# A change to a kernel

A Trainium2 kernel in Tile. Each change is traced through the code before it is run; then its result is given, and at the end why.

## The inputs

From the reference program:

~~~python
D_MODEL = 1024
BATCH = 1
SEQ = 512
DEPTH = 1
CTX_LEN = 256
GRID_W = 64
HEAD_DIM = 128
N_Q_HEADS = D_MODEL // HEAD_DIM
N_KV_HEADS = N_Q_HEADS // 4
GQA_GROUP = N_Q_HEADS // N_KV_HEADS
ROPE_AXIS_DIM = HEAD_DIM // 2
ROPE_THETA = 10000.0
Q_BLOCK = 128
CONV_DIM = D_MODEL
CONV_WIDTH = 31
PEER_HEADS = 8
PEER_N_KEYS = 128
PEER_EXPERTS = PEER_N_KEYS * PEER_N_KEYS
PEER_TOPK = 16
PEER_KEY_DIM = 256
PEER_HALF = PEER_KEY_DIM // 2
PEER_CHUNK = 128
N_MOD = 6
EPS = 1e-6
Q_W = N_Q_HEADS * HEAD_DIM
KV_W = N_KV_HEADS * HEAD_DIM
IN_SPLITS = (Q_W, Q_W + KV_W, Q_W + 2 * KV_W, Q_W + 2 * KV_W + 2 * CONV_DIM, Q_W + 2 * KV_W + 2 * CONV_DIM + D_MODEL)
IN_W = IN_SPLITS[-1] + D_MODEL
DEPTH_2 = 2
CHUNK = 64
CONV_CH = 512
CONV_WIDTH_2 = 3
GLA_HEADS = 4
GLA_DK = 64
GLA_DV = 128
GLA_KW = GLA_HEADS * GLA_DK
GLA_VW = GLA_HEADS * GLA_DV
GATE_RANK = 16
GATE_NORMALIZER = 16.0
GATE_LOG_MIN = -1.0
MIX_WIDTH = CONV_CH + GLA_VW
D_FF = 2816
N_EXPERTS = 8
TOP_K = 2
def setup_inputs(seed=0):
    out = dict(first_inputs(seed))
    for name, value in second_inputs(seed + 1).items():
        if name != "x":
            out[name + "_2"] = value
    return out
def setup_inputs(seed=0):
    import zlib
    import numpy as np
    out = dict(_drawn_inputs(seed))
    spreads = {}
    factors = {'ctx': 3.351,
     'b_mod': 2.731,
     'q_norm_g': 8.0,
     'k_norm_g': 8.0,
     'conv_b': 7.305,
     'conv_ln_b': 8.0,
     'gk_b_2': 8.0,
     'gla_norm_w_2': 8.0}
    for name, (base, spread) in spreads.items():
        noise = np.random.default_rng([zlib.crc32(name.encode()), seed]).standard_normal(out[name].shape)
        drawn = base * np.exp(spread * noise) if base else spread * noise
        out[name] = __import__('jax').numpy.asarray(drawn.astype(out[name].dtype))
    for name, factor in factors.items():
        out[name] = (out[name] * factor).astype(out[name].dtype)
    return out
~~~

## The kernel

This version passes the check below. Parts that the changes do not touch are left out, as marked.

~~~python
import math
from contextlib import ExitStack
import numpy as np
import concourse.bacc as bacc
import concourse.bass as bass
import concourse.tile as tile
from concourse import mybir
from concourse.bass_utils import run_bass_kernel_spmd
F32 = mybir.dt.float32
F32R = mybir.dt.float32r
F16 = mybir.dt.float16
BF16 = mybir.dt.bfloat16
U32 = mybir.dt.uint32
I32 = mybir.dt.int32
AF = mybir.ActivationFunctionType
OP = mybir.AluOpType
AX = mybir.AxisListType
P = 128
D = 1024
KT = 8
T = 512
NT = 4
CTX = 256
EPS = 1e-6
HALVES = slice(0, T // 2), slice(T // 2, T)
# ... lines 26 to 31 stand in the diff
    def __init__(self, ctx, tc, I):
        self.tc, self.nc, self.I = tc, tc.nc, I
        self.sb = ctx.enter_context(tc.tile_pool(name="sb", bufs=1))
        self.pp = ctx.enter_context(tc.tile_pool(name="pp", bufs=8, space=bass.MemoryType.PSUM))
        self.bg = {}
        self.last = None
        self.after = []
        self.gp = self.gv = self.mp = None
        self.nraw = 3
        self.lows = [self.nc.vector]
        self.late = self.sb
        self.places = []
        self.dr = ctx.enter_context(tc.tile_pool(name="dr", bufs=1, space=bass.MemoryType.DRAM))
        self.n = 0
        nc, sb = self.nc, self.sb
        self.cst = sb.tile([P, 4 * P + 8], F32, name="cst")
        nc.sync.dma_start(self.cst, I["cst"])
        self.ident = self.cst[:, 0:P]
        self.rot = self.cst[:, P:2 * P]
        self.iota = self.cst[:, 2 * P:3 * P]
        self.mean = self.cst[:, 3 * P:4 * P]
        self.ones = self.cst[:, 4 * P:4 * P + 1]
    def name(self, s):
        self.n += 1
        return f"{s}_{self.n}"
    def slab(self, shape, dt=F32, name="slab"):
        return self.sb.tile(shape, dt, name=self.name(name), tag="slab", bufs=8)
    def tmp(self, shape, dt=F32, name="tmp", bufs=6):
        return self.sb.tile(shape, dt, name=self.name(name), tag="tmp", bufs=bufs)
    def small(self, shape, dt=F32, name="small", bufs=8):
        return self.sb.tile(shape, dt, name=self.name(name), tag="small", bufs=bufs)
    def ps(self, shape=(P, 512), name="ps"):
        return self.pp.tile(list(shape), F32, name=self.name(name), tag="ps", bufs=8)
    def phase(self, name):
        return self.tc.tile_pool(name=name, bufs=1)
    def background(self, queue, gen, rate, later=0):
        q = self.bg.setdefault(queue, [[], 0, 0])
        q[0].append(gen)
        q[1:] = rate, later
    def pump(self, queue, n=None):
        q = self.bg[queue]
        with self.tc.high_priority(offset=-q[2]):
            for _ in range(q[1] if n is None else n):
                while q[0]:
                    if next(q[0][0], self) is not self:
                        break
                    q[0].pop(0)
    def drain(self, queue):
        while self.bg[queue][0]:
            self.pump(queue, 1)
    def raw_tile(self):
        return self.gp.tile([P, 1024], F32, name=self.name("raw"), tag="raw", bufs=self.nraw)
    def raw(self, src):
        t = self.raw_tile()
        n = src.shape[1]
        self.last = self.nc.sync.dma_start(t[:, :n], src)
        return t[:, :n]
    def raw_at(self, src, i, c0, n=1024):
        t = self.raw_tile()
        self.last = self.nc.sync.dma_start(t[:, :n], src[bass.ds(i, 1), :, c0:c0 + n].rearrange("o p n -> p (o n)"))
        return t[:, :n]
    def split(self, src, low=F32R):
        h, l = (self.places.pop(0) if self.places else None) or (
            self.sb.tile([P, 1024 if d == F32R else 2048], d, name=self.name(s), tag=s, bufs=3)
            for s, d in (("wh", F32R), ("wl", low)))
        n = src.shape[1]
        h, l = h[:, :n], l[:, :n]
        self.nc.scalar.activation(h, src, AF.Copy)
        self.lows.append(self.lows.pop(0))
        self.lows[-1].tensor_sub(l, src, f32(h))
        return h, l
# ... lines 103 to 105 left out
    def cut(self, h, l, src):
        self.nc.scalar.activation(h, src, AF.Copy)
        self.nc.vector.tensor_sub(l, src, f32(h))
    def units(self, src, nu):
        ahead = None
        for u in range(nu):
# ... lines 112 to 114 left out
            ahead = w
        yield ahead
    def mm3(self, out, ah, al, bh, bl, start, stop):
        mm = self.nc.tensor.matmul
        mm(out, ah, bh, start=start, stop=False)
        mm(out, ah, bl, start=False, stop=False)
        mm(out, al, bh, start=False, stop=stop)
    def lin(self, out, w, xh, xl, nk=KT, tick=True):
        wh, wl = w
        for k in range(nk):
            s = slice(k * P, (k + 1) * P)
            self.mm3(out, wh[:, s], wl[:, s], xh[:, k], xl[:, k], k == 0, k == nk - 1)
            if tick and k == nk // 2 - 1:
                self.half()
        if tick:
            self.tick()
    def part(self, out, w, xh, xl, s):
        wh, wl = w
# ... lines 133 to 139 left out
        for _ in last(HALVES[0]):
            pass
        done = 0
        for i, _ in enumerate(last(HALVES[1])):
# ... lines 144 to 146 left out
        for _ in range(3 - done):
# ... lines 148 to 162 left out
    def tick(self):
        self.step()
        for q in self.bg:
            self.pump(q)
    def step(self):
        self.after = [g for g in self.after if next(g, self) is not self]
    def half(self):
# ... lines 170 to 187 left out
    def rsqrt(self, src, n, scale, eps, quiet=True):
        V, G = self.nc.vector, self.nc.gpsimd
# ... lines 190 to 193 left out
        for _ in range(3):
# ... lines 195 to 204 left out
    def rstd(self, src, nk, nt, scale, eps, quiet=True):
# ... lines 206 to 212 left out
    def squares(self, x, n, nk=KT):
        acc = self.tmp([P, 512], name="sqacc")
# ... lines 215 to 222 left out
    def rms(self, x, s, then):
# ... lines 224 to 232 left out
        st = self.rstd(lambda k: sq[k][:, 0], 4, n // P, 1.0 / D, EPS)
# ... lines 234 to 247 left out
    def over(self, cvec):
        b = self.gv.tile([P, D], F32, name=self.name("over"), tag="over", bufs=1)
        for h in range(2):
            p = self.ps()
            self.spread(p, cvec[:, 4 * h:4 * h + 4], 4)
            self.nc.scalar.activation(b[:, h * 512:(h + 1) * 512], p, AF.Copy)
        return b
    def gemv(self, src, f0, nf, over, out, bias):
        V = self.nc.vector
        b = over()
        for f in range(f0, f0 + nf):
            r = self.raw_tile()
            self.nc.sync.dma_start(r, src[f - f0])
            V.scalar_tensor_tensor(r, r, 1.0, b, OP.mult, OP.mult, accum_out=out[:, f:f + 1])
            if f % 4 == 3:
                s = slice(f - 3, f + 1)
                V.tensor_add(out[:, s], out[:, s], bias[:, s])
            yield
    def setup(self):
        nc, sb, I = self.nc, self.sb, self.I
# ... lines 268 to 275 left out
        self.halves = self.v("halves")
# ... lines 277 to 280 left out
    def v(self, key):
        a, n = VEC[key]
        return self.vec[:, a:a + n]
# ... lines 284 to 295 left out
def ending(N, W, xh, xl, add):
# ... lines 297 to 301 left out
    def last(s):
# ... lines 303 to 313 left out
def mixer1(N):
    nc, I, sb = N.nc, N.I, N.sb
    V, A, PE, G = nc.vector, nc.scalar, nc.tensor, nc.gpsimd
# ... lines 317 to 320 left out
    ph = es.enter_context(N.phase("conv"))
# ... lines 322 to 325 left out
    mods = sb.tile([P, 48], F32, name="mods")
# ... lines 327 to 340 left out
    def mod_multiplied(c):
        acc = [N.tmp([P, 512], name="modacc") for _ in range(2)]
# ... lines 343 to 363 left out
    acc = N.squares(x, T)
    mod(2)
    st = N.rstd(lambda k: acc, 1, NT, 1.0 / D, EPS, quiet=False)
    next(st)
    late = mod_multiplied(0)
# ... lines 369 to 384 left out
    def gemv(f0, f1):
        return N.gemv(I["w_mod2"][f0 - 16:f1 - 16], f0, f1 - f0, lambda: cb, mods, N.v("b_mod"))
    W = N.units(I["w_in"], 44)
# ... lines 388 to 390 left out
    waiting = [4]
# ... lines 392 to 421 left out
    def context():
        acc = N.squares(ctx_, CTX)
        yield
        yield
        st = N.rstd(lambda k: acc, 1, CTX // P, 1.0 / D, EPS)
# ... lines 427 to 449 left out
        for i, n, at, rope, h, l in items:
# ... lines 451 to 480 left out
    for t in range(6):
        ah, al, o = (hxh, hxl, t * P) if t < 4 else (hch, hcl, (t - 4) * P)
        pv = N.ps()
# ... lines 484 to 492 left out
    for h0, h1, slot in ((0, 2, 2), (2, 6, 4), (6, 8, 2)):
        ss = N.ps()
        items = []
        for h in range(h0, h1):
            pq = N.ps()
            N.lin(pq, next(W), hxh, hxl)
            i, at = slot + h - h0, 4 * (h - h0)
# ... lines 500 to 503 left out
    scale = float(np.float32(128 ** -0.5))
    bufr = N.slab([P, 3072], F32R, "attnr")
    pts = bufr.rearrange("p (a s t) -> p a s t", a=2, s=6)
    def scores(h, qt):
# ... lines 508 to 516 left out
        for i in range(2):
            A.activation(e[:, i * 384:(i + 1) * 384], sc[i][:, :384], AF.Exp, bias=m[:, 2:3], scale=scale,
                         accum_out=m[:, 3 + i:4 + i])
        V.tensor_add(m[:, 5:6], m[:, 3:4], m[:, 4:5])
        V.reciprocal(m[:, 6:7], m[:, 5:6])
        A.activation(e, e, AF.Copy, scale=m[:, 6:7])
        return h, qt, e
    def values(h, qt, e):
        for i in range(2):
            tp = N.ps()
            for s in range(3):
                ss = slice((3 * i + s) * P, (3 * i + s + 1) * P)
                PE.transpose(tp[:, s * P:(s + 1) * P], e[:, ss], N.ident)
            o = (slice(None), slice(3 * i, 3 * i + 3), slice(qt % 2 * P, qt % 2 * P + P))
            N.cut(pts[:, 0][o], pts[:, 1][o], tp[:, :384].rearrange("p (s t) -> p s t", s=3))
# ... lines 532 to 538 left out
    def attention():
        work = [(h, qt) for h in range(8) for qt in range(NT)]
        st, done = [], None
# ... lines 542 to 555 left out
    N.lows = [G, V]
# ... lines 557 to 566 left out
    def convnorm():
        mb = N.ps()
        PE.matmul(mb, N.mean, csum, start=True, stop=True)
# ... lines 570 to 580 left out
        st = N.rstd(lambda k: csum, 1, NT, 1.0 / D, EPS, quiet=False)
# ... lines 582 to 598 left out
    N.drain("conv")
    if norm:
        N.follow(delayed(delayed(norm)))
    N.lows = [V]
    N.background("gemv", gemv(24, 40), 1)
    Wa, Wc, Wo = N.units(I["w_attn_o"], 8), N.units(I["w_conv_o"], 8), N.units(I["w_out"], 8)
    ya = N.slab([P, 8, T], F32, "ya")
# ... lines 606 to 619 left out
    for c in range(8):
# ... lines 621 to 624 left out
        N.lin(pc, next(Wc), cvh, cvl)
        V.tensor_mul(t, t, pc)
        V.tensor_add(t, t, ya[:, c])
        N.cut(meh[:, c], mel[:, c], t)
    x = load_x(N)
    def add(c, p, s):
        V.scalar_tensor_tensor(x[:, c, s], p, mods[:, 16 + c:17 + c], x[:, c, s], OP.mult, OP.add)
    last = ending(N, Wo, meh, mel, add)
    N.drain("gemv")
    return x, mods, gemv(40, 48), last
def peer(N, x, mods, last, gem=()):
    nc, I, sb = N.nc, N.I, N.sb
    V, A, PE, G = nc.vector, nc.scalar, nc.tensor, nc.gpsimd
    NEXP = 128
    xd = N.dr.tile([P, KT, T], F32, name="xd")
    sm = sb.tile([P, 8], F32, name="sm2")
    V.scalar_tensor_tensor(sm, mods[:, 32:40], 1.0, N.v("norm2_g"), OP.add, OP.mult)
    hh, hl = N.slab([P, KT, T], F32R, "h2h"), N.slab([P, KT, T], F32R, "h2l")
    def norm(s):
        nc.sync.dma_start(xd[:, :, s], x[:, :, s])
        yield from N.rms(x, s, lambda s: N.modulate(x[:, :, s], sm, mods[:, 24:32], hh[:, :, s], hl[:, :, s]))
    N.settle()
    lead = N.seam(last, norm, (0, 4, 7))
    keys = N.slab([P, 16, P], F32, "keys")
    nc.sync.dma_start(keys.rearrange("p a n -> p (a n)"), I["peer_keys"])
    sc = [N.slab([P, 2, 16, P], F32, "psc") for _ in range(2)]
    tk = N.slab([P, 4096], F32, "tk")
    top = tk[:, 0:1024].rearrange("p (t a k) -> p t a k", t=4, a=16)
    idx = tk[:, 1024:2048].bitcast(U32).rearrange("p (t a k) -> p t a k", t=4, a=16)
    idf = tk[:, 2048:3072].rearrange("p (t a k) -> p t a k", t=4, a=16)
    cand = [tk[:, 3072 + 400 * i:3472 + 400 * i].rearrange("p (h c) -> p h c", h=8) for i in range(2)]
    rest = tk[:, 3872:4000]
    def top16(vals, ids, src, n, work):
        V.max(vals[:, 0:8], src)
        V.max_index(ids[:, 0:8], vals[:, 0:8], src)
        V.match_replace(work[:, :n], vals[:, 0:8], src, -3.0e38)
        V.max(vals[:, 8:16], work[:, :n])
        V.max_index(ids[:, 8:16], vals[:, 8:16], work[:, :n])
    def half_scores(a, q):
        yield
        p = N.ps()
        for t in range(NT):
            PE.matmul(p[:, t * P:(t + 1) * P], q[:, t * P:(t + 1) * P], keys[:, a], start=True, stop=True)
        for i in range(2):
            A.activation(sc[i][:, :, a], p[:, i * 256:(i + 1) * 256].rearrange("p (t n) -> p t n", t=2), AF.Copy)
        with N.tc.high_priority(offset=-150):
            for t in range(NT):
                top16(top[:, t, a], idx[:, t, a], sc[t // 2][:, t % 2, a], P, rest)
    W = N.units(I["peer_wq"], 16)
    first = lead(W, 3, hh, hl)
    for a in range(16):
        if a < len(first):
            pq = first[a]
        else:
            pq = N.ps()
            N.lin(pq, next(W), hh, hl)
        q = N.tmp([P, 512], name="pq")
        A.activation(q, pq, AF.Copy)
        N.follow(half_scores(a, q))
    pk = N.slab([P, 4096], F32, "pk")
# ... lines 685 to 752 stand in the diff
        def of(n):
            return wij[:, n, 8 * q:8 * q + 8].unsqueeze(2).to_broadcast(PAIRS)
        yield o
        V.tensor_tensor(w[3], key, of(3), OP.is_equal)
        V.tensor_tensor(w[0], w[3], of(0), OP.mult)
        yield
        V.tensor_tensor(w[1], w[3], of(1), OP.mult)
# ... lines 760 to 775 stand in the diff
                p = N.ps()
                for t in range(4):
# ... lines 778 to 858 stand in the diff
    return x, last
ALPHA = float(4.0 ** 0.25)
LN_EPS = 1e-5
NF = 22
def modulation(N, l):
    if not hasattr(N, "c2s"):
# ... lines 865 to 871 stand in the diff
    N.modulate(x, A, B, h, l)
    for k in range(KT):
        N.nc.gpsimd.tensor_scalar(x[:, k], x[:, k], C[:, k:k + 1], Dc[:, k:k + 1], OP.mult, OP.add)
def enter(N, x, last, m2):
    V = N.nc.vector
    c = columns(N, 3, "en")
    fg = N.v("final_norm_g")
    V.scalar_tensor_tensor(c[:, 0:8], m2[:, 8:16], 1.0, fg, OP.add, OP.mult)
    V.tensor_scalar(c[:, 8:16], fg, ALPHA, None, OP.mult)
# ... lines 881 to 884 left out
    return uh, ul, N.seam(last, lambda s: N.rms(x, s, then), (0, 3, 5))
def norm_fm(N, x, acc, s, then):
    V, A, PE, G = N.nc.vector, N.nc.scalar, N.nc.tensor, N.nc.gpsimd
    n = s.stop - s.start
    mb = N.ps()[:, :n]
    PE.matmul(mb, N.mean, acc[:, s], start=True, stop=True)
    sq = []
    for k in range(0, KT, 2):
# ... lines 893 to 896 left out
        G.tensor_add(t[:, 0], t[:, 0], t[:, 1])
        sq.append(t)
    yield
    st = N.ps()
    for i, t in enumerate(sq):
        for j in range(n // P):
            PE.matmul(st[:, j:j + 1], t[:, 0, j * P:(j + 1) * P], N.ones, start=i == 0 and j == 0, stop=i == 3,
                      skip_group_check=True)
    r = N.rsqrt(st[:, :n // P], n // P, 1.0 / D, LN_EPS)
# ... lines 906 to 911 left out
def residual(N, x, p, g1p, k, acc, s):
    N.nc.vector.scalar_tensor_tensor(x[:, k, s], p, g1p, x[:, k, s], OP.mult, OP.add)
    if k == 0:
        N.nc.gpsimd.tensor_scalar(acc[:, s], x[:, k, s], 1.0, 1.0, OP.mult, OP.mult)
    else:
        (N.nc.vector if k >= 6 else N.nc.gpsimd).tensor_add(acc[:, s], acc[:, s], x[:, k, s])
def mixer2(N, l, x, uh, ul, lead, m2):
    nc, I, sb = N.nc, N.I, N.sb
    V, A, PE, G = nc.vector, nc.scalar, nc.tensor, nc.gpsimd
    W = N.units(I[f"w_in{l}"], 25)
# ... lines 922 to 926 left out
    p, *pk = lead(W, 5, uh, ul)
    pk, pq = pk[:2], pk[2:]
    gl = N.tmp([P, 512], name="glow")
    A.activation(gl, p, AF.Copy)
    dec = sb.tile([P, 2, 8], F32, name=N.name("dec"), tag="dec", bufs=1)
    def gates():
        ps = [N.ps() for _ in range(2)]
        m = [N.tmp([P, 512], name="gm") for _ in range(2)]
        e = aux[:, 6:8]
        for j in range(2):
            b = N.v(f"gk_b{l}")[:, j:j + 1]
            PE.matmul(ps[j], N.gk2(l)[0:16, j * P:(j + 1) * P], gl[0:16], start=True, stop=True)
            V.tensor_scalar(m[j], ps[j], b, 0.0, OP.add, OP.min)
            A.activation(e[:, j], ps[j], AF.Abs, bias=b)
        A.activation(e, e, AF.Exp, scale=-1.0)
        A.activation(e, e, AF.Ln, bias=1.0)
# ... lines 943 to 963 left out
        for _ in range(3):
# ... lines 965 to 973 left out
    pv = [N.ps() for _ in range(NT)]
# ... lines 975 to 999 left out
    st = N.slab([P, 2, 8, 256], F32, "gst")
    scm = N.slab([P, 2, 4, 512], F32, "scm")
    on = scm[:, 1]
    def states():
        for c in range(8):
            for j in range(2):
                if c == 0:
                    G.memset(st[:, j, 0], 0.0)
                if c < 7:
                    p = N.ps()
                    PE.matmul(p[:, :256], kt[:, c // 2, j, c % 2], vt[:, c // 2, j * 256:(j + 1) * 256], start=True, stop=True)
                    V.scalar_tensor_tensor(st[:, j, c + 1], st[:, j, c], dec[:, j, c:c + 1], p[:, :256], OP.mult, OP.add)
            if c % 2:
                yield
    def scores():
        G.memset(scm[:, 0], 0.0)
        for t in range(NT):
            p = N.ps()
            ts = slice(t * P, (t + 1) * P)
            for h in range(4):
                PE.matmul(p[:, h * P:(h + 1) * P], kin[:, h // 2, ts], qin[:, h, ts], start=True, stop=True)
            V.copy_predicated(scm[:, 0, t], N.causal, p)
            yield
    def heads():
        for h in range(4):
            o = N.ps()
            for t in range(NT):
                ts = slice(t * P, (t + 1) * P)
                PE.matmul(o[:, ts], vt[:, t, h * P:(h + 1) * P], scm[:, 0, t, h * P:(h + 1) * P], start=t == 0, stop=True,
                          skip_group_check=True)
                for c in range(2):
                    cs = slice(t * P + c * 64, t * P + c * 64 + 64)
                    hs = slice(h % 2 * P, h % 2 * P + P)
                    PE.matmul(o[:, cs], st[:, h // 2, 2 * t + c, hs], qin[:, h, cs], start=False, stop=True,
# ... lines 1034 to 1043 left out
            N.cut(yh[:, 4 + h], yl[:, 4 + h], on[:, h])
            yield
    for h in range(4):
        p = N.ps()
        N.lin(p, next(W), uh, ul)
# ... lines 1049 to 1054 left out
    cw = N.v(f"conv_w{l}")
    N.background("pe_heads", heads(), 1)
    for c in range(4):
        pc = N.ps()
        N.lin(pc, next(W), uh, ul)
        cc = N.tmp([P, 512], name="cc")
        A.activation(cc, pc, AF.Copy)
        ph = N.ps()
        N.lin(ph, next(W), uh, ul)
        z = N.tmp([P, 512], name="z")
        V.tensor_mul(z, cc, ph)
        V.tensor_scalar(cc, z, cw[:, 3 * c + 2:3 * c + 3], 1.0, OP.mult, OP.mult)
        for j in (1, 0):
            s = 2 - j
            V.scalar_tensor_tensor(cc[:, s:], z[:, :T - s], cw[:, 3 * c + j:3 * c + j + 1], cc[:, s:], OP.mult, OP.add)
        pb = N.ps()
        N.lin(pb, next(W), uh, ul)
# ... lines 1072 to 1077 stand in the diff
    return acc, ending(N, N.units(I[f"w_out{l}"], 8), yh, yl,
                       lambda c, p, s: residual(N, x, p, g1p[:, c:c + 1], c, acc, s))
def next_input(N, x, acc, last, stages, g, b, sc, sh):
    V = N.nc.vector
    c = columns(N, 4, "ni")
    V.scalar_tensor_tensor(c[:, 0:8], sc, 1.0, g, OP.add, OP.mult)
    V.scalar_tensor_tensor(c[:, 8:16], sc, 1.0, b, OP.add, OP.mult)
    V.tensor_add(c[:, 8:16], c[:, 8:16], sh)
    V.tensor_scalar(c[:, 16:24], g, ALPHA, None, OP.mult)
# ... lines 1087 to 1090 left out
    return uh, ul, N.seam(last, lambda s: norm_fm(N, x, acc, s, then), stages)
def ffn(N, x, uh, ul, lead, m2):
    nc, I = N.nc, N.I
    V, A = nc.vector, nc.scalar
    Wg, Wu = N.units(I["ffn_gate"], NF), N.units(I["ffn_up"], NF)
    W = (next(w) for _ in range(NF) for w in (Wg, Wu))
    first = lead(W, 5, uh, ul)
    xd = N.dr.tile([P, KT * T], F32, name="xd2")
    nc.sync.dma_start(xd, x.rearrange("p k t -> p (k t)"))
    hh, hl = ([N.slab([P, 8, T], F32R, "ffh") for _ in range(3)] for _ in range(2))
    def product():
        if first:
            return first.pop(0)
        p = N.ps()
        N.lin(p, next(W), uh, ul)
        return p
    for f in range(NF):
# ... lines 1108 to 1110 left out
        h, l = hh[f // 8][:, f % 8], hl[f // 8][:, f % 8]
        V.tensor_mul(t, t, pu)
        N.cut(h, l, t)
# ... lines 1114 to 1117 left out
    acc = N.tmp([P, 512], name="xacc")
    def down(d, p, s, parts=range(3)):
        for i in parts:
            if (d, i) not in w:
                w[d, i] = N.split(N.raw(I["ffn_down"][d][:, i * 1024:min(NF * P, i * 1024 + 1024)]))
            wh, wl = w[d, i]
            for j in range(wh.shape[1] // P):
                f = 8 * i + j
                ws = slice(j * P, (j + 1) * P)
                N.mm3(p, wh[:, ws], wl[:, ws], hh[i][:, j, s], hl[i][:, j, s], f == 0, f == NF - 1)
            if f < NF - 1:
                yield
        if f == NF - 1:
            residual(N, x, p, g2p[:, d:d + 1], d, acc, s)
            yield
    w = {}
    for d in range(6):
        for _ in down(d, N.ps(), ALL):
            N.tick()
        w.clear()
    p6 = [N.ps()[:, :T // 2] for _ in HALVES]
    for p, s in zip(p6, HALVES):
        for _ in down(6, p, s, (0,)):
            pass
    N.tick()
    N.hold(0)
    def last(s):
# ... lines 1145 to 1152 left out
NE = 8
# ... lines 1154 to 1157 left out
def moe(N, x, acc, last, m2):
    nc, I, sb, tc = N.nc, N.I, N.sb, N.tc
    V, A, PE, G = nc.vector, nc.scalar, nc.tensor, nc.gpsimd
# ... lines 1161 to 1186 left out
    rows = N.slab([P, 4, D], F32, "rows")
    g2p = columns(N, 1, "g2p")
    V.tensor_scalar(g2p, m2[:, 40:48], 1.0, None, OP.add)
    for i, src in enumerate((g2p, N.v("ln2_g1"), N.v("ln2_b1"))):
# ... lines 1191 to 1196 left out
    def to_tokens(dst, src, ts=range(NT)):
# ... lines 1198 to 1204 left out
    at = [0]
# ... lines 1206 to 1228 left out
        early = 4 if s is HALVES[1] else 0
# ... lines 1230 to 1240 left out
    halves = [norm(s) for s in HALVES]
    N.seam(last, lambda s: halves[HALVES.index(s)], (0, 4, 7))
    for _ in range(3):
# ... lines 1244 to 1246 left out
    mx, ix, e12 = area(32), area(32, U32), area(32)
# ... lines 1248 to 1264 left out
    S, before = area(24).bitcast(F16), area(24).bitcast(F16)
# ... lines 1266 to 1269 left out
    sums = area(16).bitcast(F16)
    V.tensor_add(sums, before[:, 16:48], before[:, 0:32])
    pp = N.ps()
# ... lines 1273 to 1293 left out
    at32, over = (area(32).rearrange("p (t e) -> p t e", e=NE) for _ in range(2))
# ... lines 1295 to 1305 left out
    for src, dst in ((N.iota[:, 0:NE], byrank), (n, many)):
# ... lines 1307 to 1323 left out
    gr, gw = (area(8).rearrange("p (a t) -> p a t", a=2) for _ in range(2))
# ... lines 1325 to 1343 left out
    def gather(h):
        y = N.slab([P, NT, 2, 512], name="y")
        s = slice(h * 512, (h + 1) * 512)
        for t in range(NT):
            for i in range(2):
                G.indirect_dma_start(out=y[:, t, i], out_offset=None, in_=ybuf[h],
                                     in_offset=bass.IndirectOffsetOnAxis(ap=get[:, i, t:t + 1], axis=0))
            for i in range(2):
                V.scalar_tensor_tensor(xr[t][:, s], y[:, t, i], gw[:, i, t:t + 1], xr[t][:, s], OP.mult, OP.add)
# ... lines 1353 to 1356 left out
    for place, r in enumerate(order):
        e = nc.sync.value_load(ints[0:1, r:r + 1], min_val=0, max_val=NE - 1)
        nxt = rows_in(N, order[place + 1], xbuf) if place < NE - 1 else iter(())
        late = []
        def ahead(q):
# ... lines 1362 to 1388 left out
def rows_now(N, ut, row, iota):
    n = CAPS[0]
    V, PE = N.nc.vector, N.nc.tensor
    pick = []
# ... lines 1393 to 1442 left out
def more_rows(N, r, e, gu, down, rows, xe, ybuf, ahead, behind, late):
    nc = N.nc
    V, A, PE, G = nc.vector, nc.scalar, nc.tensor, nc.gpsimd
# ... lines 1446 to 1457 left out
        ps = [N.ps(), N.ps()]
# ... lines 1459 to 1482 left out
        ps = [N.ps(), N.ps()]
# ... lines 1484 to 1497 left out
def few_rows(N, r, e, gu, down, rows, xe, ybuf, ahead, behind, late):
    nc = N.nc
    V, A, PE = nc.vector, nc.scalar, nc.tensor
# ... lines 1501 to 1504 left out
    def turn(g, m):
        p = N.ps()
        for j in range(m):
            PE.transpose(p[:, j * P:(j + 1) * P], ht[:, g + j], N.ident)
        h = hs[g // 12]
        s = slice(g % 12, g % 12 + m)
        N.cut(h[:, 0, s], h[:, 1, s], p[:, 0:m * P].rearrange("p (j t) -> p j t", t=P))
    for f in range(0, NF, 2):
        ps = N.ps()
# ... lines 1514 to 1523 left out
        pv, tv = ps.rearrange("p (f u n) -> p f u n", f=2, u=2), t[:, 0:256].rearrange("p (f n) -> p f n", f=2)
# ... lines 1525 to 1546 left out
def dense_experts(N, trips, ud, wd, rows, xr):
    nc, tc, I = N.nc, N.tc, N.I
    V, A, PE, G = nc.vector, nc.scalar, nc.tensor, nc.gpsimd
# ... lines 1550 to 1608 left out
def tiles(w, order=None):
# ... lines 1610 to 1649 left out
def halves():
    c = np.zeros((P, 4), np.float32)
    for i in range(2):
        c[i * 64:(i + 1) * 64, i] = 1.0
        c[i * 64:(i + 1) * 64, 2 + i] = 0.125
    return c
def rope_table():
    rows = T // 64
    row = np.repeat(np.arange(rows, dtype=np.float32), 64)
    col = np.tile(np.arange(64, dtype=np.float32), rows)
    inv = (np.float32(10000.0) ** (-np.arange(0, 64, 2, dtype=np.float32) / np.float32(64))).astype(np.float32)
    out = np.zeros((P, 2, T), np.float32)
    for base, pos in ((0, row), (64, col)):
        ang = (pos[None, :] * inv[:, None]).astype(np.float32)
        for half in (0, 32):
            out[base + half:base + half + 32, 0] = np.cos(ang)
            out[base + half:base + half + 32, 1] = np.sin(ang)
    return out.reshape(P, 2 * T)
def pack(a):
    a = {k: np.asarray(v) for k, v in a.items()}
    out = {"cst": constants(), "rope": rope_table()}
    cc = np.stack([a["c"][0], a["c_ctx"]], axis=1)
# ... lines 1672 to 1677 left out
    vec["halves"] = halves()
    for l in range(2):
# ... lines 1680 to 1689 left out
        out[f"w_in{l}"] = tiles(np.concatenate(order + [pad], axis=1))
        out[f"w_v{l}"] = chunks(w[:, 2048:2560])
        out[f"w_out{l}"] = tiles(a["w_out_2"][l])
        out[f"ada_w{l}"] = np.ascontiguousarray(a["ada_w_2"][l].T).reshape(48, P, D)
# ... lines 1694 to 1697 left out
    out["moe_gu"] = np.stack(gu, axis=4).reshape(NE, NF, P, 2 * D)
# ... lines 1699 to 1704 left out
    out["gk_w2"] = np.ascontiguousarray(a["gk_w2_2"].transpose(1, 0, 2)).reshape(16, 512)
# ... lines 1706 to 1708 left out
    out["ffn_down"] = np.ascontiguousarray(wd).reshape(8, P, NF * P)
    out["vec"] = np.ascontiguousarray(np.concatenate([vec[k] for k, _ in VECS], axis=1))
# ... lines 1711 to 1713 left out
    out["w_mod2"] = np.ascontiguousarray(a["w_mod"][0][:, 2 * D:].T).reshape(32, P, D)
    order = []
    for c in range(8):
        order += [12 + c, 20 + c]
        if c == EARLY - 1:
            order += [8, 9, 10, 11, *range(8)]
    order += list(range(28, 44))
    out["w_in"] = tiles(a["w_in"][0], order)
    wv = a["w_in"][0][:, 1280:1536].reshape(KT, P, 256).transpose(1, 0, 2)
    out["w_in"][1 + EARLY] = np.ascontiguousarray(wv).reshape(P, 2048)
# ... lines 1724 to 1729 stand in the diff
        out[k] = tiles(a[k][0])
    return out
def build(tc, nc, I):
    with ExitStack() as ctx:
        N = Net(ctx, tc, I)
        N.setup()
        with tc.manual_schedule(engines={mybir.EngineType.PE}):
            with tc.tile_pool(name="early", bufs=1) as N.gp:
# ... lines 1738 to 1753 stand in the diff
            acc, last = mixer2(N, 1, x, *start, m1)
            late.close()
            N.gp = N.mp = ctx.enter_context(tc.tile_pool(name="moe", bufs=1))
            N.nraw = MOE_RAW
            moe(N, x, acc, last, m1)
def kernel(**inputs):
    arrays = pack(inputs)
    nc = bacc.Bacc("TRN2", target_bir_lowering=False, num_devices=1)
    I = {k: nc.dram_tensor(f"in_{k}_dram", a.shape, F32, kind="ExternalInput").ap() for k, a in arrays.items()}
    I["out"] = nc.dram_tensor("out_0_dram", (T, D), F32, kind="ExternalOutput").ap()
# ... lines 1764 to 1767 left out
~~~

## The check

Each version is built for the chip and then run in the instruction-level simulator with its race detector on. The run must end, and the outputs must be finite and agree with the reference within bounds. A version can fail by a data race, a semaphore race, a deadlock, NaN or inf, wrong values, a read of memory that it has not written, or a refusal by the build. The simulator fills memory that was never written with NaN and refuses most reads of bytes that still belong to an earlier tile. Tile gives a tile its slot at its first write; tiles of one tag take their slots in the order in which the code first writes them, while other ready work may be reordered; a deadlock over slots is found when the kernel is built.

## Change 1, to the kernel above

~~~diff
--- before.py
+++ after.py
@@ -26,6 +26,8 @@
 ALL = slice(0, T)
 CONVW = 31
 EARLY = 2
+DN = 384
+DT = DN // P
 def f32(ap):
     return ap.bitcast(F32)
 class Net:
@@ -685,68 +687,121 @@
     parts = [pk[:, i * 512:(i + 1) * 512].rearrange("p (t h k) -> p t h k", t=4, h=8) for i in range(8)]
     best, pos, posf, eid, ew, ei, ej, ix = parts
     pos, ix = pos.bitcast(U32), ix.bitcast(I32)
-    wij = N.slab([P, 4, T, 2], F16, "wij")
     AB = [(a, 16 // (a + 1)) for a in range(8)]
-    def choose():
-        V.tensor_copy(idf, idx)
-        i0 = idf.rearrange("p t (h c) k -> p t h c k", c=2)
-        V.tensor_scalar(i0[:, :, :, 0], i0[:, :, :, 0], 128.0, None, OP.mult)
-        for t in range(NT):
-            for src, dst in ((top, cand[0]), (idf, cand[1])):
-                s = src[:, t].rearrange("p (h c) k -> p h c k", c=2)
-                o = 0
-                for a, n in AB:
-                    V.tensor_tensor(dst[:, :, o:o + n], s[:, :, 0, a:a + 1].to_broadcast([P, 8, n]), s[:, :, 1, 0:n], OP.add)
-                    o += n
-                V.tensor_tensor(dst[:, :, o:o + 8], s[:, :, 0, 8:16], s[:, :, 1, 0:1].to_broadcast([P, 8, 8]), OP.add)
+    own = N.slab([P, 4, 1024], F32, "own")
+    ox, oy = own[:, 0], own[:, 1]
+    oid, ow, oact = own[:, 2, 0:P].bitcast(I32), own[:, 2, P:2 * P], own[:, 2, 2 * P:3 * P]
+    def choose(t):
+        V.tensor_copy(idf[:, t], idx[:, t])
+        i0 = idf[:, t].rearrange("p (h c) k -> p h c k", c=2)
+        V.tensor_scalar(i0[:, :, 0], i0[:, :, 0], 128.0, None, OP.mult)
+        for src, dst in ((top, cand[0]), (idf, cand[1])):
+            s = src[:, t].rearrange("p (h c) k -> p h c k", c=2)
+            o = 0
+            for a, n in AB:
+                V.tensor_tensor(dst[:, :, o:o + n], s[:, :, 0, a:a + 1].to_broadcast([P, 8, n]), s[:, :, 1, 0:n], OP.add)
+                o += n
+            V.tensor_tensor(dst[:, :, o:o + 8], s[:, :, 0, 8:16], s[:, :, 1, 0:1].to_broadcast([P, 8, 8]), OP.add)
+        yield
+        for h in range(8):
+            w = N.tmp([P, P], name="rest")
+            top16(best[:, t, h], pos[:, t, h], cand[0][:, h], 50, w)
             yield
-            for h in range(8):
-                w = N.tmp([P, P], name="rest")
-                top16(best[:, t, h], pos[:, t, h], cand[0][:, h], 50, w)
+        V.tensor_copy(posf[:, t], pos[:, t])
+        for h in range(8):
+            for k in range(0, 16, 8):
+                w = N.tmp([P, 512], name="pick")[:, :400].rearrange("p (k c) -> p k c", c=50)
+                V.tensor_tensor(w, N.iota[:, :50].unsqueeze(1).to_broadcast([P, 8, 50]),
+                                posf[:, t, h, k:k + 8].unsqueeze(2).to_broadcast([P, 8, 50]), OP.is_equal)
+                V.tensor_tensor(w, w, cand[1][:, h].unsqueeze(1).to_broadcast([P, 8, 50]), OP.mult)
+                V.tensor_reduce(eid[:, t, h, k:k + 8], w, AX.X, OP.add)
+            yield
+        b2, w2 = best[:, t], ew[:, t]
+        V.tensor_tensor(w2, b2, b2[:, :, 0:1].to_broadcast([P, 8, 16]), OP.subtract)
+        A.activation(w2, w2, AF.Exp)
+        z = N.tmp([P, 16], name="z")
+        V.tensor_reduce(z[:, 0:8], w2, AX.X, OP.add)
+        V.reciprocal(z[:, 8:16], z[:, 0:8])
+        V.tensor_tensor(w2, w2, z[:, 8:16].unsqueeze(2).to_broadcast([P, 8, 16]), OP.mult)
+        if t == DT:
+            V.tensor_copy(oid, eid[:, t].rearrange("p h k -> p (h k)"))
+            V.tensor_copy(ow, w2.rearrange("p h k -> p (h k)"))
+        yield
+    def halves():
+        d = slice(0, DT)
+        V.tensor_copy(ix[:, d], eid[:, d])
+        xi, xj = pos.bitcast(I32)[:, d], posf.bitcast(I32)[:, d]
+        V.tensor_scalar(xi, ix[:, d], 7, None, OP.arith_shift_right)
+        V.tensor_scalar(xj, ix[:, d], 127, None, OP.bitwise_and)
+        V.tensor_copy(ei[:, d], xi)
+        V.tensor_copy(ej[:, d], xj)
+        yield
+    def sparse():
+        one = ph.tile([P, P], F32R, name="one")
+        A.activation(one, N.ident, AF.Copy)
+        for h in range(2):
+            p = N.ps()
+            for k in range(4):
+                for i, part in enumerate((hh, hl)):
+                    PE.matmul(p[:, k * P:(k + 1) * P], part[:, 4 * h + k, DN:], one, start=i == 0, stop=i == 1)
+            A.activation(ox[:, h * 512:(h + 1) * 512], p, AF.Copy)
+        yield
+        def gather(n):
+            g = N.slab([P, 4, 1024], F32, "rows")
+            for j in range(4):
+                a = 4 * n + j
+                G.indirect_dma_start(out=g[:, j], out_offset=None, in_=I["peer_urows" if a < P else "peer_vrows"],
+                                     in_offset=bass.IndirectOffsetOnAxis(ap=oid[:, a % P:a % P + 1], axis=0))
+            return g
+        ahead = gather(0)
+        for n in range(P // 2):
+            g = ahead
+            if n < P // 2 - 1:
+                ahead = gather(n + 1)
+            for j in range(4):
+                a = 4 * n + j
+                if a < P:
+                    V.scalar_tensor_tensor(g[:, j], g[:, j], 1.0, ox, OP.mult, OP.mult, accum_out=oact[:, a:a + 1])
+                elif a == P:
+                    V.tensor_scalar(oy, g[:, j], oact[:, 0:1], None, OP.mult)
+                else:
+                    V.scalar_tensor_tensor(oy, g[:, j], oact[:, a - P:a - P + 1], oy, OP.mult, OP.add)
+                if a == P - 1:
+                    A.activation(oact, oact, AF.Gelu)
+                    V.tensor_mul(oact, oact, ow)
                 yield
-            V.tensor_copy(posf[:, t], pos[:, t])
-            for h in range(8):
-                for k in range(16):
-                    w = N.tmp([P, P], name="pick")
-                    V.scalar_tensor_tensor(w[:, :50], N.iota[:, :50], posf[:, t, h, k:k + 1], cand[1][:, h], OP.is_equal,
-                                           OP.mult, accum_out=eid[:, t, h, k:k + 1])
-                yield
-        b2, w2 = best.rearrange("p t h k -> p (t h) k"), ew.rearrange("p t h k -> p (t h) k")
-        V.tensor_tensor(w2, b2, b2[:, :, 0:1].to_broadcast([P, 32, 16]), OP.subtract)
-        A.activation(w2, w2, AF.Exp)
-        z = N.tmp([P, 64], name="z")
-        V.tensor_reduce(z[:, 0:32], w2, AX.X, OP.add)
-        V.reciprocal(z[:, 32:64], z[:, 0:32])
-        V.tensor_tensor(w2, w2, z[:, 32:64].unsqueeze(2).to_broadcast([P, 32, 16]), OP.mult)
-        V.tensor_copy(ix, eid)
-        xi, xj = pos.bitcast(I32), posf.bitcast(I32)
-        V.tensor_scalar(xi, ix, 7, None, OP.arith_shift_right)
-        V.tensor_scalar(xj, ix, 127, None, OP.bitwise_and)
-        V.tensor_copy(ei, xi)
-        V.tensor_copy(ej, xj)
-        yield
+    def sparse_add(x):
+        for h in range(2):
+            p = N.ps()
+            for k in range(4):
+                PE.transpose(p[:, k * P:(k + 1) * P], oy[:, (4 * h + k) * P:(4 * h + k + 1) * P], N.ident)
+            for k in range(4):
+                f = 4 * h + k
+                V.scalar_tensor_tensor(x[:, f, DN:], p[:, k * P:(k + 1) * P], mods[:, 40 + f:41 + f], x[:, f, DN:],
+                                       OP.mult, OP.add)
     def twice(a):
-        return a.unsqueeze(2).to_broadcast([P, T, 2])
-    def turn():
+        return a.unsqueeze(2).to_broadcast([P, DN, 2])
+    def turn(wij):
         for n, src in enumerate((ew, ei, ej)):
             p = N.ps()
-            for t in range(NT):
+            for t in range(DT):
                 PE.transpose(p[:, t * P:(t + 1) * P], src[:, t].rearrange("p h k -> p (h k)"), N.ident)
+            p = p[:, :DN]
             if n:
                 A.activation(wij[:, n + 1], twice(p), AF.Copy)
             else:
-                t = N.tmp([P, 512], name="ws")
+                t = N.tmp([P, DN], name="ws")
                 A.activation(t, p, AF.Copy, scale=32768.0)
                 A.activation(wij[:, 0], twice(t), AF.Copy)
                 V.tensor_sub(wij[:, 1], twice(t), wij[:, 0])
-    Wd = N.dr.tile([16, P, 8, 512], F32, name="Wd")
-    Gd = N.dr.tile([NEXP, P, T], F32, name="Gd")
+    Wd = N.dr.tile([32, P, DN // 32, 128], F32, name="Wd")
+    Gd = N.dr.tile([NEXP, P, DN], F32, name="Gd")
     es = ExitStack()
     ph = es.enter_context(N.phase("onehots"))
     iota = ph.tile([P, P], F16, name="iota")
     V.tensor_copy(iota, N.iota)
     PAIRS = [P, 8, P // 2, 2]
-    def onehots(q):
+    def onehots(q, wij):
         o = [ph.tile([P, 8, P], F16, name=N.name("oh"), tag=f"oh{i}", bufs=2) for i in range(4)]
         w = [a.rearrange("p t (n b) -> p t n b", b=2) for a in o]
         key = iota.rearrange("p (n b) -> p n b", b=2).unsqueeze(1).to_broadcast(PAIRS)
@@ -760,16 +815,17 @@
         V.tensor_tensor(w[2], key, of(2), OP.is_equal)
         yield
     def weigh():
-        turn()
-        yield
-        made = onehots(0)
+        wij = N.slab([P, 4, DN, 2], F16, "wij")
+        turn(wij)
+        yield
+        made = onehots(0, wij)
         o = list(made)[0]
         yield
-        for q in range(T // 8):
-            if q % 8 == 0:
-                st = [N.slab([P, 64, 64], F32, "wst") for _ in range(2)]
-            if q < T // 8 - 1:
-                made = onehots(q + 1)
+        for q in range(DN // 8):
+            if q % 4 == 0:
+                st = N.slab([P, P, 32], F32, "wst")
+            if q < DN // 8 - 1:
+                made = onehots(q + 1, wij)
                 nxt = next(made)
             for half in range(2):
                 next(made, None)
@@ -778,81 +834,85 @@
                     for i in range(2):
                         PE.matmul(p[:, t * P:(t + 1) * P], o[i][:, 4 * half + t], o[2][:, 4 * half + t],
                                   start=i == 0, stop=i == 1)
-                pv = p.rearrange("p (t i) -> p i t", t=4)
-                at = q % 8 * 8 + 4 * half
-                for i in range(2):
-                    A.activation(st[i][:, :, at:at + 4], pv[:, i * 64:(i + 1) * 64], AF.Copy, scale=1.0 / 32768.0)
-                if half and q % 8 == 7:
-                    for i in range(2):
-                        nc.sync.dma_start(Wd[i * 8:(i + 1) * 8, :, q // 8].rearrange("g j n -> j g n"),
-                                          st[i].rearrange("p (g i) t -> p g (i t)", g=8))
+                at = q % 4 * 8 + 4 * half
+                A.activation(st[:, :, at:at + 4], p.rearrange("p (t i) -> p i t", t=4), AF.Copy, scale=1.0 / 32768.0)
+                if half and q % 4 == 3:
+                    nc.sync.dma_start(Wd[:, :, q // 4].rearrange("g j n -> j g n"), st.rearrange("p (g i) t -> p g (i t)", g=32))
                 yield
             o = nxt
     N.settle()
-    N.background("choose", choose(), 2)
+    for t in (DT, *range(DT)):
+        N.background("choose", choose(t), 2, 100)
+    N.background("choose", halves(), 2, 100)
     W = N.units(I["peer_u"], NEXP)
+    due = 0.0
     for i in range(NEXP):
-        p = N.ps()
-        N.lin(p, next(W), hh, hl)
-        g = N.tmp([P, 512], name="gelu")
+        p = N.ps()[:, :DN]
+        N.lin(p, next(W), hh[:, :, :DN], hl[:, :, :DN])
+        g = N.tmp([P, DN], name="gelu")
         A.activation(g, p, AF.Gelu)
         nc.sync.dma_start(Gd[i], g)
-        if i == 48:
+        if i == 10:
+            N.bg["choose"][1] = 1
+            N.background("sparse", sparse(), 0, 300)
+        if i == 62:
             N.drain("choose")
             N.background("pe_w", weigh(), 1)
-        if i > 48 and not N.bg["pe_w"][0] and gem:
+        if i == 112:
+            N.drain("pe_w")
             for e in gem:
                 N.background("gemv", e, 1)
-            gem = ()
-    N.drain("pe_w")
+        if i > 10:
+            due += 0.5 if i < 112 else 2
+            N.pump("sparse", int(due))
+            due -= int(due)
     es.close()
-    ya = N.slab([P, KT, T], F32, "ya")
-    for e in gem:
-        N.background("gemv", e, 1)
     def weighted(g):
-        a, b = N.slab([P, 8, T], name="ga"), N.slab([P, 8, 8, 64], name="wa")
-        nc.sync.dma_start(a, Gd[8 * g:8 * g + 8].rearrange("i j t -> j i t"))
-        nc.sync.dma_start(b.rearrange("p c i t -> p (c i t)"), Wd[g].rearrange("j c n -> j (c n)"))
-        ch, cl = N.slab([P, 8, T], F32R, "ch"), N.slab([P, 8, T], F32R, "cl")
-        for i in range(8):
-            ai = a[:, i].rearrange("p (c t) -> p c t", t=64)
-            G.tensor_mul(ai, ai, b[:, :, i])
-            N.cut(ch[:, i], cl[:, i], a[:, i])
-        return ch, cl
-    def values(g, half, ps, ch, cl, s):
-        for q in range(2):
-            for j in range(2):
-                vh, vl = N.split(N.raw(I["peer_v"][g, half, q][:, j * 1024:(j + 1) * 1024]))
-                for b in range(2):
-                    i = 4 * q + 2 * j + b
-                    for d in range(4):
-                        w = slice(b * 512 + d * P, b * 512 + (d + 1) * P)
-                        N.mm3(ps[d], vh[:, w], vl[:, w], ch[:, i, s], cl[:, i, s], i == 0, i == 7)
-                yield
-    for g in range(15):
-        ch, cl = weighted(g)
+        x = N.slab([P, 2, 4, DN], F32, "gw")
+        y = N.slab([P, 2, 4, DN], F32R, "cw")
+        nc.sync.dma_start(x[:, 0], Gd[4 * g:4 * g + 4].rearrange("i j t -> j i t"))
+        nc.sync.dma_start(x[:, 1].rearrange("p i t -> p (i t)"), Wd[g].rearrange("j c n -> j (c n)"))
+        w = x[:, 1].rearrange("p i t -> p (i t)").rearrange("p (c i t) -> p i c t", i=4, t=32)
+        for i in range(4):
+            ai = x[:, 0, i].rearrange("p (c t) -> p c t", t=32)
+            G.tensor_mul(ai, ai, w[:, i])
+            N.cut(y[:, 0, i], y[:, 1, i], x[:, 0, i])
+        return y
+    def values(g, half, q, ps, y, s, first, last):
+        for j in range(2):
+            vh, vl = N.split(N.raw(I["peer_v"][g, half, q][:, j * 1024:(j + 1) * 1024]))
+            for b in range(2):
+                i = 2 * j + b
+                for d in range(4):
+                    w = slice(b * 512 + d * P, b * 512 + (d + 1) * P)
+                    N.mm3(ps[d], vh[:, w], vl[:, w], y[:, 0, i, s], y[:, 1, i, s], first and i == 0, last and i == 3)
+            yield
+    sums = [N.ps()[:, :DN] for _ in range(KT)]
+    ahead = weighted(0)
+    for g in range(30):
+        y = ahead
+        ahead = weighted(g + 1)
         for half in range(2):
-            ps = [N.ps() for _ in range(4)]
-            for n, _ in enumerate(values(g, half, ps, ch, cl, ALL)):
-                if n % 2:
-                    N.tick()
-            for d in range(4):
-                k = 4 * half + d
-                if g == 0:
-                    V.tensor_copy(ya[:, k], ps[d])
-                else:
-                    V.tensor_add(ya[:, k], ya[:, k], ps[d])
+            for _ in values(g // 2, half, g % 2, sums[4 * half:4 * half + 4], y, slice(0, DN), g == 0, g == 29):
+                pass
+            N.tick()
+            N.pump("sparse", 3)
     if "gemv" in N.bg:
         N.drain("gemv")
-    ch, cl = weighted(15)
+    N.drain("sparse")
+    y = ahead, weighted(31)
     x = N.slab([P, KT, T], F32, "x")
     nc.sync.dma_start(x, xd)
     for k in range(KT):
-        V.scalar_tensor_tensor(x[:, k], ya[:, k], mods[:, 40 + k:41 + k], x[:, k], OP.mult, OP.add)
+        V.scalar_tensor_tensor(x[:, k, :DN], sums[k], mods[:, 40 + k:41 + k], x[:, k, :DN], OP.mult, OP.add)
     def last(s):
+        if s is HALVES[1]:
+            sparse_add(x)
+            s = slice(s.start, DN)
         for half in range(2):
-            ps = [N.ps()[:, :T // 2] for _ in range(4)]
-            yield from values(15, half, ps, ch, cl, s)
+            ps = [N.ps()[:, :s.stop - s.start] for _ in range(4)]
+            for q in range(2):
+                yield from values(15, half, q, ps, y[q], s, q == 0, q == 1)
             for d in range(4):
                 k = 4 * half + d
                 V.scalar_tensor_tensor(x[:, k, s], ps[d], mods[:, 40 + k:41 + k], x[:, k, s], OP.mult, OP.add)
@@ -865,7 +925,9 @@
         N.c2s = N.sb.tile([P, 8], F32, name="c2s")
         N.nc.scalar.activation(N.c2s, N.v("c_2"), AF.Silu)
     m = N.sb.tile([P, 48], F32, name=f"mod2_{l}")
-    return m, N.gemv(N.I[f"ada_w{l}"], 0, 48, lambda: N.over(N.c2s), m, N.v(f"ada_b{l}"))
+    def gen(f0, f1):
+        return N.gemv(N.I[f"ada_w{l}"][f0:f1], f0, f1 - f0, lambda: N.over(N.c2s), m, N.v(f"ada_b{l}"))
+    return m, gen
 def columns(N, n, name):
     return N.sb.tile([P, 8 * n], F32, name=N.name(name), tag="cols", bufs=3)
 def derive(N, x, A, B, h, l, C, Dc):
@@ -1072,6 +1134,7 @@
         V.tensor_mul(cc, cc, pb)
         N.cut(yh[:, c], yl[:, c], cc)
     N.drain("pe_heads")
+    N.drain("gemv")
     g1p = columns(N, 1, "g1p")
     V.tensor_scalar(g1p, m2[:, 16:24], 1.0, None, OP.add)
     acc = N.tmp([P, 512], name="xacc")
@@ -1724,6 +1787,8 @@
     out["peer_keys"] = np.ascontiguousarray(a["peer_keys"][0].transpose(3, 0, 1, 2)).reshape(P, 2048)
     out["peer_wq"] = tiles(a["peer_wq"][0])
     out["peer_u"] = tiles(a["peer_u"][0].T)
+    out["peer_urows"] = np.ascontiguousarray(a["peer_u"][0])
+    out["peer_vrows"] = np.ascontiguousarray(a["peer_v"][0])
     v = a["peer_v"][0].reshape(16, 2, 4, P, 2, 512)
     out["peer_v"] = np.ascontiguousarray(v.transpose(0, 4, 1, 3, 2, 5)).reshape(16, 2, 2, P, 2048)
     for k in ("w_conv_o", "w_attn_o", "w_out"):
@@ -1738,16 +1803,17 @@
                 N.gv = N.gp
                 x, mods, late, last = mixer1(N)
                 (m0, gem0), (m1, gem1) = (modulation(N, l) for l in range(2))
-                x, last = peer(N, x, mods, last, (late, gem0))
+                x, last = peer(N, x, mods, last, (late, gem0(0, 16)))
                 start = enter(N, x, last, m0)
             late = ExitStack()
             N.gp = N.late = late.enter_context(tc.tile_pool(name="late", bufs=1))
             N.nraw = 6
             N.second()
-            acc, last = mixer2(N, 0, x, *start, m0)
             with tc.tile_pool(name="gemv", bufs=1) as N.gv:
+                N.background("gemv", gem0(16, 48), 2)
+                acc, last = mixer2(N, 0, x, *start, m0)
                 start = next_input(N, x, acc, last, (0, 4, 7), N.v("ln1_g0"), N.v("ln1_b0"), m0[:, 32:40], m0[:, 24:32])
-                N.background("gemv", gem1, 1)
+                N.background("gemv", gem1(0, 48), 1)
                 x, acc, last = ffn(N, x, *start, m0)
                 N.drain("gemv")
             start = next_input(N, x, acc, last, (0, 2, 3), N.v("ln2_g0"), N.v("ln2_b0"), m1[:, 8:16], m1[:, 0:8])
~~~

### Trace

1. Inventory, in the diff's order.
   - `DN = 384`, `DT = 3`: tokens 0..383 stay dense, and 384..511 go sparse.
   - `wij` moves into `weigh`. A slab `own` `[P,4,1024]` appears, with views `ox`, `oy`, `oid`, `ow`, `oact`.
   - `choose` becomes per-tile; `halves`, `sparse` and `sparse_add` are new.
   - `Wd` is `[32,P,12,128]` and `Gd` is `[128,P,384]`. One `st` slab `[P,128,32]` replaces two.
   - The expert loop gets new rates. Values accumulate in eight PSUM tiles `sums`; `weighted` takes 4 experts.
   - `modulation` returns a range generator. `mixer2` drains "gemv", and the gemv pool opens earlier.
   - `pack` adds `peer_urows` and `peer_vrows`.

2. `choose(t)`. Order is `(DT, 0, 1, 2)`, so tile 3 comes first. The pick builds `[P,8,50]` in a 512-column tmp (400 used). It compares iota 0..49 with `posf[:, t, h, k:k+8]`, multiplies by `cand[1][:, h]` and reduces over X, giving 8 ids. k = 0 and 8 cover all 16. `z` is `[P,16]`: sums in 0:8, reciprocals in 8:16. Every `eid` and `ew` element of tile t is written before it is read.

3. Is `oid` written before the first gather? One `choose` has 1 + 8 + 8 + 1 = 18 yields, and `if t == DT` copies `oid` and `ow` before the 18th. At rate 2, one tick per `lin`, pump 18 falls at i = 8. "sparse" is queued at i = 10 with rate 0. `due` reaches 1 at i = 12. The writes precede in code, and the views share one tile, so the dependency is tracked. After i = 10 the rate is 1, and `N.drain("choose")` at i = 62 finishes tiles 0..2 and `halves()` before `weigh` reads `ei`, `ej` and `ew`.

4. `sparse` start. `ph` is bound after the definition but before the first pump, and `es.close()` comes after the last use of `one`. `part[:, 4h+k, DN:]` is [feature, token]; against the identity it gives token by feature. Four groups share one bank with `start=i == 0`. Does a later start spoil an earlier group? It clears bits, not data, as the Trainium skill's PSUM page says, and each group finishes its i = 1 matmul before the next begins. The result hh + hl is right in `ox`. Both operands are F32R, written as such.

5. Sparse arithmetic. For n = 0, a = 0..3; for n = 32, a = 128..131; the last n = 63 gives a = 252..255. `gather(n + 1)` stops at n = 62. `oact[:, a]` is written for all 128 columns; at a = 127 come Gelu and the product with `ow`. At a = 128 `oy` is written whole by `tensor_scalar`, later trips accumulate. Ids are 128·i + j, and `peer_u[0]` is [E, D] because the dense path transposes it. `peer_v[0]` reshapes with experts outermost, so rows match too. The indirect form is that of `ybuf`.

6. Slab slots, 8 of 16 KiB. `own`, `rows` and `st` are each 16384 bytes; gw and cw are 12288, wij 6144. Could slots deadlock?
   - Choosing: hh, hl, tk, pk, own and two rows = 7.
   - At `turn`: tk is gone and wij is present = 7.
   - Later: hh, hl, own, wij, st and two rows = 7.
   - Values loop: own, two rows, y, gw, next cw = 6.
   - End: own, two cw, x, uh, ul = 6.

   In code order, eight live tiles never stand in front of a ninth, and releases depend only on earlier code.

7. `weigh`. q runs 0..47 and `st` is renewed at q % 4 == 0. `at` goes 0, 4, ..., 28, which fills 32 columns. The store `Wd[:, :, q // 4]` has index 0..11, with n = 4·32 = 128. The view `p (g i) t -> p g (i t)` with g = 32 matches it. In `turn` only `p[:, :DN]` is read, so the unwritten quarter of the bank is not touched.

8. `weighted(g)`. `Gd[4g:4g+4]` fills `[4,384]`. `Wd[g]` is `[P,12,128]`, 1536 elements in order (c, i, t), and is read as `p (c i t) -> p i c t`: 12·4·32. The GpSimd multiply has only SBUF operands. Groups 0..29 run in the loop; `ahead` is then group 30, and `y = ahead, weighted(31)`. `values(15, half, q, ...)` uses them, giving experts 120..127. Coverage is complete.

9. Eight PSUM tiles `sums` occupy all of "ps" for 30 trips. Does anything inside the loop ask for a ninth? `N.tick()` pumps "gemv", and `gem0(0, 16)` begins with `over()`, which calls `N.ps()` twice. "gemv" is filled at i = 112. Ticks at i = 113..127 are 15. `late` covers f = 40..47, 8 yields. The ninth tick, i = 121, exhausts `late` and goes on into `gem0`, where `b = over()` runs. So both banks are requested before `sums`, and the remaining trips touch only raw tiles and VectorE. `over` is called once per generator, which closes the question.

10. The other queues there: `sparse` uses PSUM only before its first yield, at i = 12, and "pe_w" is drained at i = 112. Sparse pumps: about 50 up to i = 111, 32 up to 127, then 60·3 = 180. That exceeds the 257 yields, and `N.drain("sparse")` follows anyway.

11. Accumulation groups in `sums`: `start` only at g == 0, i == 0, `stop` at g = 29, i = 3. Each tile has its own bank, so no other start clears its bits. VectorE then adds each into `x[:, k, :DN]` after x is reloaded from `xd`, which frees the banks for `last`.

12. `last(s)`. HALVES[0] is 0..255. HALVES[1] triggers `sparse_add`, then s = 256..383. Yields remain 2·2·2 = 8, so the stages (0, 3, 5) still fit. `oy` transposed gives [feature, token], added to columns 384..511. The tokens partition exactly. The seam body is left out, but its printed part passes `HALVES[1]` itself, so the `is` test holds.

13. Modulation. `gem0(0, 16)` fills columns 0..15, which `enter` reads, and is drained in `peer`. `gem0(16, 48)` is queued after the new `N.gv` is bound. `N.drain("gemv")` stands before `g1p` reads 16..23, and `next_input` reads 24..39 later. In `mixer2(N, 1, ...)` the key still exists with an empty list. Is there room for `over()` beside `lead(W, 5, ...)`? `ffn` likewise starts from `lead(W, 5, ...)` with a fresh gemv queued, which makes the room likely but does not show it; lines 922 to 926 are left out. The `over` tile of 4 KiB now overlaps mixer2(0), but it sat beside the same late pool in ffn.

14. Weighing. No fault was found. The riskiest access is the PSUM request by `over()` near the eight `sums`, closed by `if i == 112:` queuing it early enough. The next is the gather through `oid`, closed by the copy under `if t == DT:`. What remains open is hidden seam code and total space, where only `one` (512 bytes) is new beside `onehots`. The forecast is a pass.

Verdict before the run: it passes the check (chance of passing: 79 in 100).

### Result

The version passed the check. It also gave the right result on a Trainium2 chip.

## Why change 1 passed

A near version deadlocked:

~~~text
DeadlockException: Deadlock detected!
Tile ps_1984_13672 (needed by I-13673, InstMatmult from kernel.py::188) is waiting for a slot of tag 'ps' of pool 'pp' (bufs=8); all of that tag's slots are held by ps_1901_12911, ps_1902_12912, ps_1903_12913, ps_1904_12914, ps_1905_12915, ps_1906_12916, ps_1907_12917, ps_1908_12918.
Tile raw_2001_13829 (needed by I-13830, InstDMACopy from kernel.py::262) is waiting for a slot of tag 'raw' of pool 'early' (bufs=3); all of that tag's slots are held by raw_1986_13684, raw_1993_13750, raw_1998_13799.
[cut]
~~~

From that version to this one (the hunks that bear on the fault; 5 others are left out):

~~~diff
--- before.py
+++ after.py
@@ -859,45 +859,47 @@
             N.drain("choose")
             N.background("pe_w", weigh(), 1)
+        if i == 112:
+            N.drain("pe_w")
+            for e in gem:
+                N.background("gemv", e, 1)
         if i > 10:
             due += 0.5 if i < 112 else 2
             N.pump("sparse", int(due))
             due -= int(due)
-    N.drain("pe_w")
     es.close()
-    for e in gem:
-        N.background("gemv", e, 1)
     def weighted(g):
-        a, b = N.slab([P, 8, DN], F32R, name="ga"), N.slab([P, DN // 32, 8, 32], F32R, name="wa")
-        nc.sync.dma_start(f32(a), Gd[8 * g:8 * g + 8].rearrange("i j t -> j i t"))
-        nc.sync.dma_start(f32(b).rearrange("p c i t -> p (c i t)"), Wd[g].rearrange("j c n -> j (c n)"))
-        for i in range(8):
-            ai = a[:, i].rearrange("p (c t) -> p c t", t=32)
-            G.tensor_mul(f32(ai), f32(ai), f32(b[:, :, i]))
-            N.cut(b[:, :, i], ai, f32(ai))
-        return b, a
-    def values(g, half, ps, ch, cl, s, first, last):
-        c = slice(s.start // 32, s.stop // 32)
-        for q in range(2):
-            for j in range(2):
-                vh, vl = N.split(N.raw(I["peer_v"][g, half, q][:, j * 1024:(j + 1) * 1024]))
-                for b in range(2):
-                    i = 4 * q + 2 * j + b
-                    for d in range(4):
-                        w = slice(b * 512 + d * P, b * 512 + (d + 1) * P)
-                        N.mm3(ps[d].rearrange("p (c t) -> p c t", t=32), vh[:, w], vl[:, w], ch[:, c, i],
-                              cl[:, i, s].rearrange("p (c t) -> p c t", t=32), first and i == 0, last and i == 7)
-                yield
+        x = N.slab([P, 2, 4, DN], F32, "gw")
+        y = N.slab([P, 2, 4, DN], F32R, "cw")
+        nc.sync.dma_start(x[:, 0], Gd[4 * g:4 * g + 4].rearrange("i j t -> j i t"))
+        nc.sync.dma_start(x[:, 1].rearrange("p i t -> p (i t)"), Wd[g].rearrange("j c n -> j (c n)"))
+        w = x[:, 1].rearrange("p i t -> p (i t)").rearrange("p (c i t) -> p i c t", i=4, t=32)
+        for i in range(4):
+            ai = x[:, 0, i].rearrange("p (c t) -> p c t", t=32)
+            G.tensor_mul(ai, ai, w[:, i])
+            N.cut(y[:, 0, i], y[:, 1, i], x[:, 0, i])
+        return y
+    def values(g, half, q, ps, y, s, first, last):
+        for j in range(2):
+            vh, vl = N.split(N.raw(I["peer_v"][g, half, q][:, j * 1024:(j + 1) * 1024]))
+            for b in range(2):
+                i = 2 * j + b
+                for d in range(4):
+                    w = slice(b * 512 + d * P, b * 512 + (d + 1) * P)
+                    N.mm3(ps[d], vh[:, w], vl[:, w], y[:, 0, i, s], y[:, 1, i, s], first and i == 0, last and i == 3)
+            yield
     sums = [N.ps()[:, :DN] for _ in range(KT)]
-    for g in range(15):
-        ch, cl = weighted(g)
+    ahead = weighted(0)
+    for g in range(30):
+        y = ahead
+        ahead = weighted(g + 1)
         for half in range(2):
-            for n, _ in enumerate(values(g, half, sums[4 * half:4 * half + 4], ch, cl, slice(0, DN), g == 0, g == 14)):
-                if n % 2:
-                    N.tick()
-                    N.pump("sparse", 3)
+            for _ in values(g // 2, half, g % 2, sums[4 * half:4 * half + 4], y, slice(0, DN), g == 0, g == 29):
+                pass
+            N.tick()
+            N.pump("sparse", 3)
     if "gemv" in N.bg:
         N.drain("gemv")
     N.drain("sparse")
-    ch, cl = weighted(15)
+    y = ahead, weighted(31)
     x = N.slab([P, KT, T], F32, "x")
     nc.sync.dma_start(x, xd)
~~~

The easiest place to break is the PSUM budget. The eight tiles of `sums = [N.ps()[:, :DN] for _ in range(KT)]` take all eight slots of tag `ps` at their first matmuls and hold them until `x` is updated after the loop. Once all eight are written, and while further matmuls into each of them follow on PE, a new `N.ps()` inside the loop can therefore never get a slot.

`N.tick()` in that loop pumps "gemv", and the first step of `gem0(0, 16)` runs `over()`, which calls `N.ps()` twice.

The line that keeps it right is `if i == 112:` with `N.background("gemv", e, 1)`. Fifteen ticks follow, at i = 113..127. `late` uses eight with `lambda: cb`, and the ninth, at i = 121, runs `over()` before `sums` exists.

The near version queued `gem` after the expert loop. Its four ticks per trip reached `over()` in the third trip. The message has `ps_1984_13672` waiting while `ps_1901_12911` to `ps_1908_12918`, eight consecutive names and likely `sums`, hold every slot. The next raw name is `raw_1986_13684`, which fits two `ps` names and then `gemv`'s first raw tile. The waiting raw tile is likely a consequence.

The rule, eight slots and no ninth while all are held, comes from the code and the message.

The trace in hindsight. The forecast was right. Step 9 decided it: the recount gives 15 ticks, eight yields of `late`, and `over()` at i = 121, as written. Step 10 also recounts: 50 + 32 + 180 = 262 pumps against 257 yields.

Step 12 rested partly on the unprinted seam body. Step 13 rested partly on unprinted lines of `mixer2`, and step 14 left total space open. The pass settles the space and slot doubts for the build, and the chip run also gave the right result.

To carry over. When a change holds every PSUM slot of a tag across a loop, list each background generator pumped in that loop. Count ticks to show that its last request for that tag comes before the slots are taken.
